# A change to a kernel

A Trainium2 kernel in Tile for eight cores. Each change is traced through the code before it is run; then its result is given, and at the end why.

## The inputs

From the reference program:

~~~python
D_MODEL = 2048
BATCH = 1
SEQ = 1024
DEPTH = 1
MIX_WIDTH = D_MODEL
DA_HEADS = 8
DA_HEAD_DIM = 64
DA_WIDTH = DA_HEADS * 2 * DA_HEAD_DIM
GDN_HEADS = 8
GDN_HEAD_DIM = 128
GDN_WIDTH = GDN_HEADS * GDN_HEAD_DIM
CONV_K = 4
GDN_CHUNK = 64
Q_BLOCK = 128
REL_BUCKETS = 32
REL_MAX_DIST = 128
RMS_EPS = 1e-6
NEG_INF = -1e30
IN_COLS = 4 * DA_WIDTH + 4 * GDN_WIDTH + 2 * GDN_HEADS
kernel_name = "hymba_diffattn_gdn_hybrid"
_drawn_inputs = setup_float32
def setup_float32(seed: int = 0) -> dict:
    key = jax.random.key(0)
    ks = jax.random.split(key, 16)
    f32 = jnp.float32
    x = jax.random.normal(ks[0], (BATCH, SEQ, D_MODEL), f32)
    norm_w = 1.0 + 0.02 * jax.random.normal(ks[1], (DEPTH, D_MODEL), f32)
    w_in = jax.random.normal(ks[2], (DEPTH, D_MODEL, IN_COLS), f32) * (D_MODEL ** -0.5)
    w_out = jax.random.normal(ks[3], (DEPTH, MIX_WIDTH, D_MODEL), f32) * (MIX_WIDTH ** -0.5)
    lambda_q1 = 0.1 * jax.random.normal(ks[4], (DEPTH, DA_HEAD_DIM), f32)
    lambda_k1 = 0.1 * jax.random.normal(ks[5], (DEPTH, DA_HEAD_DIM), f32)
    lambda_q2 = 0.1 * jax.random.normal(ks[6], (DEPTH, DA_HEAD_DIM), f32)
    lambda_k2 = 0.1 * jax.random.normal(ks[7], (DEPTH, DA_HEAD_DIM), f32)
    da_subln_w = 1.0 + 0.02 * jax.random.normal(ks[8], (DEPTH, 2 * DA_HEAD_DIM), f32)
    rel_bias = 0.5 * jax.random.normal(ks[9], (REL_BUCKETS, DA_HEADS), f32)
    conv_w = jax.random.normal(ks[10], (DEPTH, CONV_K, 3 * GDN_WIDTH), f32) * (CONV_K ** -0.5)
    a_log = jnp.log(jax.random.uniform(ks[11], (DEPTH, GDN_HEADS), f32, 1.0, 16.0))
    dt_bias = 0.1 * jax.random.normal(ks[12], (DEPTH, GDN_HEADS), f32)
    gdn_norm_w = 1.0 + 0.02 * jax.random.normal(ks[13], (DEPTH, GDN_HEAD_DIM), f32)
    final_norm_w = 1.0 + 0.02 * jax.random.normal(ks[14], (D_MODEL,), f32)
    return {"x": x, "norm_w": norm_w, "w_in": w_in, "w_out": w_out,
            "lambda_q1": lambda_q1, "lambda_k1": lambda_k1, "lambda_q2": lambda_q2, "lambda_k2": lambda_k2,
            "da_subln_w": da_subln_w, "rel_bias": rel_bias, "conv_w": conv_w, "a_log": a_log,
            "dt_bias": dt_bias, "gdn_norm_w": gdn_norm_w, "final_norm_w": final_norm_w}
def setup_float32(seed=0):
    import zlib
    import numpy as np
    out = dict(_drawn_inputs(seed))
    spreads = {}
    factors = {'norm_w': 3.085,
     'lambda_k1': 5.876,
     'lambda_q2': 6.25,
     'da_subln_w': 8.0,
     'dt_bias': 8.0,
     'gdn_norm_w': 8.0,
     'final_norm_w': 2.785}
    for name, (base, spread) in spreads.items():
        noise = np.random.default_rng([zlib.crc32(name.encode()), seed]).standard_normal(out[name].shape)
        drawn = base * np.exp(spread * noise) if base else spread * noise
        out[name] = __import__('jax').numpy.asarray(drawn.astype(out[name].dtype))
    for name, factor in factors.items():
        out[name] = (out[name] * factor).astype(out[name].dtype)
    return out
def setup_inputs():
    return {k: jnp.asarray(v).astype(jnp.bfloat16) for k, v in setup_float32(0).items()}
~~~

## The kernel

This version passes the check below. Parts that the changes do not touch are left out, as marked.

~~~python
import math
import numpy as np
import ml_dtypes
# ... lines 4 to 10 stand in the diff
ACT = mybir.ActivationFunctionType
AX = mybir.AxisListType
T = 1024
D = 2048
KT = 16
NB = 8
EPS = 1e-6
# ... lines 18 to 24 stand in the diff
        "w_out": (None, None, CORES),
        "rel_bias": (None, CORES),
        "a_log": (None, CORES),
        "dt_bias": (None, CORES),
        "final_norm_w": (CORES,),
    }
def _bucket(n):
    n = np.maximum(n, 0)
    large = 16 + (np.log(np.maximum(n, 16).astype(np.float32) / np.float32(16)) / np.float32(math.log(128 / 16)) * np.float32(16)).astype(np.int32)
    large = np.minimum(large, 31)
    return np.where(n < 16, n, large)
def _consts():
    p = np.arange(128)
    ident = np.eye(128, dtype=np.float32)
# ... lines 39 to 53 left out
def kernel(tc, ins, outs):
# ... lines 55 to 57 left out
    w_out = ins["w_out"][0, :, :]
# ... lines 59 to 61 left out
    cb_d = nc.inline_tensor(cb_np, name="cb_const")
    oh_d = nc.inline_tensor(oh_np, name="oh_const")
    rb_d = nc.dram_tensor("rb_scratch", [1, 1152], BF)
    pid = nc.partition_id()
    import contextlib
    es = contextlib.ExitStack()
    with es:
        const = es.enter_context(tc.sbuf_pool(name="const", bufs=1))
        big = es.enter_context(tc.sbuf_pool(name="big", bufs=1))
        wk = es.enter_context(tc.sbuf_pool(name="wk", bufs=2))
        pst = es.enter_context(tc.psum_pool(name="pst", bufs=2))
        ees = contextlib.ExitStack()
        early = ees.enter_context(tc.sbuf_pool(name="early", bufs=1))
        wv = w_in.rearrange("(k p) c -> p k c", p=128)
        xv = x.rearrange("(b p) d -> p b d", p=128)
        wg = early.tile([128, KT, 384], BF, name="wg")
# ... lines 78 to 112 stand in the diff
        nc.scalar.dma_start(out=vrow[29:30, :], in_=ins["gdn_norm_w"][:, :])
        nc.scalar.dma_start(out=cf[:], in_=cf_d[:, :])
        lamv = const.tile([128, 4, 64], BF, name="lamv")
        for i, n in enumerate(("lambda_q1", "lambda_k1", "lambda_q2", "lambda_k2")):
            nc.scalar.dma_start(out=lamv[:, i, :], in_=ins[n][0:1, :].to_broadcast([128, 64]))
        ad = const.tile([128, 2], BF, name="ad")
        nc.scalar.dma_start(out=ad[:, 0:1], in_=ins["a_log"][:, :].to_broadcast([128, 1]))
        nc.scalar.dma_start(out=ad[:, 1:2], in_=ins["dt_bias"][:, :].to_broadcast([128, 1]))
        fw = const.tile([128, 256], BF, name="fw")
        nc.scalar.dma_start(out=fw[:], in_=ins["final_norm_w"][:].unsqueeze(0).to_broadcast([128, 256]))
        rbt = const.tile([33, 1], BF, name="rbt")
        nc.vector.memset(rbt[:], MASKED)
# ... lines 125 to 174 stand in the diff
            nc.vector.tensor_tensor_reduce(lj[:], lamv[:, 2 * i, :], lamv[:, 2 * i + 1, :], 1.0, 0.0, ALU.mult, ALU.add, lam[:, i:i + 1])
        nc.scalar.activation(lam[:, 0:2], lam[:, 0:2], ACT.Exp)
        nc.vector.tensor_tensor(lam[:, 2:3], lam[:, 1:2], lam[:, 0:1], ALU.subtract)
        nc.vector.tensor_scalar(lam[:, 2:3], lam[:, 2:3], -LAMBDA_INIT, None, ALU.add)
        rbrow = const.tile([1, 1152], BF, name="rbrow")
        for c in range(3):
            rps = pst.tile([1, 384], F32, name="rps", tag="t")
            nc.tensor.matmul(rps[:], lhsT=rbt[:], rhs=oht[:, c * 384:(c + 1) * 384], start=True, stop=True)
            nc.scalar.copy(rbrow[:, c * 384:(c + 1) * 384], rps[:])
        nc.sync.dma_start(out=rb_d[:, :], in_=rbrow[:])
        biast = big.tile([128, T], BF, name="biast")
        src = rb_d[:, :]
        biasr = early.tile([128, T], BF, name="biasr")
        nc.sync.dma_start(out=biasr[:], in_=bass.AP(src.tensor, 0, [[1, 128], [1, T]]))
        for h in range(2):
# ... lines 190 to 204 stand in the diff
        beta = const.tile([128, NB], F32, name="beta")
        sp = const.tile([128, 4, NB], F32, name="sp")
        gdec = const.tile([128, NB], F32, name="gdec")
        nc.scalar.activation(ea[:], ad[:, 0:1], ACT.Exp)
        nc.scalar.activation(beta[:], ab[:, :, 0], ACT.Exp, scale=-1.0)
        nc.vector.tensor_scalar(beta[:], beta[:], 1.0, None, ALU.add)
        nc.vector.reciprocal(beta[:], beta[:])
        nc.vector.tensor_scalar(sp[:, 0, :], ab[:, :, 1], dtb[:], None, ALU.add)
        nc.vector.tensor_scalar(sp[:, 1, :], sp[:, 0, :], 0.0, None, ALU.max)
        nc.scalar.activation(sp[:, 2, :], sp[:, 0, :], ACT.Abs)
        nc.scalar.activation(sp[:, 2, :], sp[:, 2, :], ACT.Exp, scale=-1.0)
        nc.scalar.activation(sp[:, 3, :], sp[:, 2, :], ACT.Ln, bias=1.0)
        nc.vector.tensor_tensor(gdec[:], sp[:, 1, :], sp[:, 3, :], ALU.add)
# ... lines 218 to 251 stand in the diff
                nc.tensor.matmul(gr_ps[:, c, :], lhsT=onesf, rhs=gu[:], start=True, stop=True)
            nc.vector.tensor_copy(glast[:, h * 4:h * 4 + 4], gr_ps[:, :, 127])
            md = early.tile([128, 4, 128], F32, name="md")
            nc.vector.tensor_tensor(md[:], causal.unsqueeze(1).to_broadcast([128, 4, 128]), gr_ps[:], ALU.subtract)
            nc.scalar.activation(eG[:, h * 4:h * 4 + 4, :], gr_ps[:], ACT.Exp)
            for c in range(4):
                nc.scalar.activation(Dm[:, h * 4 + c, :], md[:, c, :], ACT.Exp, bias=gcol[:, h * 4 + c:h * 4 + c + 1])
        expg = const.tile([128, NB], F32, name="expg")
        egl = const.tile([128, NB], F32, name="egl")
        kdf = const.tile([128, NB], F32, name="kdf")
        bge = const.tile([128, NB], F32, name="bge")
        nc.scalar.activation(expg[:], gcol[:], ACT.Exp)
        nc.scalar.activation(egl[:], glast[:], ACT.Exp)
# ... lines 265 to 270 stand in the diff
        for nm, i, sc in (("k", 1, rqk[:, 1, :]), ("q", 0, rqk[:, 0, :]), ("v", 2, beta[:])):
            tp = pst.tile([128, NB, 128], BF, name="tpk", tag="t")
            for c in range(NB):
                nc.tensor.transpose(tp[:, c, :], qkvs[i][:, c * 128:(c + 1) * 128], ident)
            o = big.tile([128, NB, 128], BF, name=f"tok_{nm}")
            nc.vector.tensor_tensor(o[:], tp[:], bcn(sc), ALU.mult)
            tok[nm] = o
        kh, qh, vb = tok["k"], tok["q"], tok["v"]
        hT = {}
        for nm in ("k", "q"):
            tp = pst.tile([128, NB, 128], BF, name="tph", tag="t")
            for c in range(NB):
                nc.tensor.transpose(tp[:, c, :], tok[nm][:, c, :], ident)
            o = big.tile([128, NB, 128], BF, name=f"hT_{nm}")
            nc.scalar.copy(o[:], tp[:])
# ... lines 286 to 299 stand in the diff
            def gp(dt=F32):
                return psB.tile([128, 4, 128], dt, name="gp", tag="gd")
            def st(nm):
                if nm in ("N1T", "N2T", "N3T"):
                    return wk.tile([128, 4, 128], BF, name=nm)
                return wk.tile([128, 4, 128], BF, name="st", bufs=12)
            def mm4(lhs, rhs, dt=F32):
                ps = gp(dt)
                for c in range(4):
                    nc.tensor.matmul(ps[:, c, :], lhsT=lhs[:, c, :], rhs=rhs[:, c, :], start=True, stop=True)
                return ps
            def tr4(a):
                ps = gp(BF)
                for c in range(4):
                    nc.tensor.transpose(ps[:, c, :], a[:, c, :], ident)
                return ps
            def ev(nm, ps, eng):
                o = st(nm)
                if eng == "a":
                    nc.scalar.copy(o[:], ps[:])
                else:
                    nc.vector.tensor_copy(o[:], ps[:])
                return o
            def evadd(nm, ps, a):
                o = st(nm)
                nc.vector.tensor_tensor(o[:], ps[:], a[:], ALU.add)
# ... lines 326 to 332 stand in the diff
            for i, c in enumerate(cs):
                nc.tensor.matmul(kk[:, i, :], lhsT=khT[:, c, :], rhs=khT[:, c, :], start=True, stop=True)
            N = st("N")
            for i, c in enumerate(cs):
                nc.vector.scalar_tensor_tensor(N[:, i, :], kk[:, i, :], nbeta[:, c:c + 1], Dm[:, c, :], ALU.mult, ALU.mult)
            for i, c in enumerate(cs):
                nc.tensor.matmul(qk[:, i, :], lhsT=qhT[:, c, :], rhs=khT[:, c, :], start=True, stop=True)
            qkm = st("qkm")
            nc.vector.tensor_tensor(qkm[:], qk[:], Dm[:, g * 4:g * 4 + 4, :], ALU.mult)
            qkt_ps = tr4(qkm)
            nc.scalar.copy(qkT[:, g * 4:g * 4 + 4, :], qkt_ps[:])
            NT = ev("NT", tr4(N), "a")
            N0, N0T = mask("N0", N, masks[0]), mask("N0T", NT, masksT[0])
            NlT = [None] + [mask(f"N{l}T", NT, masksT[l]) for l in (1, 2, 3)]
            idb = ident.unsqueeze(1).to_broadcast([128, 4, 128])
            Y = st("Y0")
            nc.vector.tensor_tensor(Y[:], N0T[:], idb, ALU.add)
            P, PT = N0, N0T
            for lv in range(3):
# ... lines 352 to 356 left out
                Y = evadd("Y", mm4(P, Y), Y)
            X = ev("X", tr4(Y), "a")
            for l in (1, 2, 3):
                C = ev("C", mm4(NlT[l], X), "a")
                if l < 3:
                    Xn = evadd("Xn", mm4(Y, C), X)
                    Y = evadd("Y", mm4(C, Y), Y)
                    X = Xn
                else:
                    ps = mm4(C, Y)
                    nc.vector.tensor_tensor(YT[:, g * 4:g * 4 + 4, :], ps[:], Y[:], ALU.add)
            ps = gp()
            for i, c in enumerate(cs):
                nc.tensor.matmul(ps[:, i, :], lhsT=kbg[:, c, :], rhs=YT[:, c, :], start=True, stop=True)
            nc.scalar.mul(nwT[:, g * 4:g * 4 + 4, :], ps[:], -1.0)
        qT = big.tile([128, T], BF, name="qT")
        kTt = big.tile([128, T], BF, name="kTt")
        for s, dst in ((0, qT), (1, kTt)):
# ... lines 375 to 392 stand in the diff
            nc.scalar.activation(th[:], ps[:, 128:384], ACT.Tanh, scale=hr[:, b:b + 1])
            gzt = big.tile([128, 256], BF, name=f"gz{b}")
# ... lines 395 to 410 stand in the diff
            nc.gpsimd.tensor_scalar(s1[:, 0:1], s1[:, 0:1], 1.0 / 128, EPS, ALU.mult, ALU.add)
            nc.gpsimd.tensor_tensor(s1[:, 1:2], s1[:, 0:1], neghalf[:, 0:1], ALU.pow)
            nc.gpsimd.tensor_tensor(s1[:, 1:2], s1[:, 1:2], hr[:, b:b + 1], ALU.mult)
            og = wk.tile([128, 128], BF, name="og")
# ... lines 415 to 514 stand in the diff
~~~

## The check

Each version is built for the chip and then run in the instruction-level simulator with its race detector on. The run must end, and the outputs must be finite and agree with the reference within bounds. A version can fail by a data race, a semaphore race, a deadlock, NaN or inf, wrong values, a read of memory that it has not written, or a refusal by the build. The simulator fills memory that was never written with NaN and refuses most reads of bytes that still belong to an earlier tile. Tile gives a tile its slot at its first write; tiles of one tag take their slots in the order in which the code first writes them, while other ready work may be reordered; a deadlock over slots is found when the kernel is built.

## Change 1, to the kernel above

~~~diff
--- before.py
+++ after.py
@@ -4,7 +4,6 @@
 import concourse.bass as bass
 import concourse.tile as tile
 from concourse import mybir
-from concourse.kernels.custom_comms.mesh import tile_mesh_allgather_device
 BF = mybir.dt.bfloat16
 F32 = mybir.dt.float32
 ALU = mybir.AluOpType
@@ -18,7 +17,9 @@
 LAMBDA_INIT = 0.8 - 0.6 * math.exp(-0.3 * 0)
 CORES = ("core_a", "core_b", "hbm")
 GROUPS = [list(range(8))]
-NPIECE = 4
+KL = 4
+NXP = (16 - KL) // 4
+PIECES = [(0, 1), (2, 3), (4, 5), (6,), (7,)]
 MASKED = -1e30
 def input_shard_spec():
     return {
@@ -78,35 +79,45 @@
         wqk = early.tile([128, KT, 256], BF, name="wqk")
         wx = big.tile([128, KT, 384], BF, name="wx")
         wab = early.tile([128, KT, 16], BF, name="wab")
-        xT = [big.tile([128, T], BF, name=f"xT{k}") for k in range(KT)]
-        def wsec(dst, col, sec, k0, k1):
-            nc.sync.dma_start(out=dst[:, k0:k1, col * 128:(col + 1) * 128], in_=wv[:, k0:k1, bass.ds(pid * 128 + sec * 1024, 128)])
+        xT = [big.tile([128, T], BF, name=f"xT{k}") for k in range(KL)]
+        xg = [big.tile([128, 8, 4, 128], BF, name=f"xg{j}") for j in range(NXP)]
+        xo = early.tile([128, D], BF, name="xo")
+        xTo = early.tile([128, KT, 128], BF, name="xTo")
+        def xrhs(kt, h):
+            if kt < KL:
+                return xT[kt][:, h * 512:(h + 1) * 512].rearrange("p (a b) -> p a b", a=4)
+            return xg[(kt - KL) // 4][:, h * 4:(h + 1) * 4, (kt - KL) % 4, :]
+        def xblk(kt, b):
+            if kt < KL:
+                return xT[kt][:, b * 128:(b + 1) * 128]
+            return xg[(kt - KL) // 4][:, b, (kt - KL) % 4, :]
+        def wsec(dst, col, sec, k0, k1, eng=None):
+            (eng or nc.sync).dma_start(out=dst[:, k0:k1, col * 128:(col + 1) * 128], in_=wv[:, k0:k1, bass.ds(pid * 128 + sec * 1024, 128)])
         cb = const.tile([128, 11 * 128], BF, name="cb")
         ident = cb[:, 0:128]
         onesb = cb[:, 128:256]
         masks = [cb[:, 256 + i * 128:384 + i * 128] for i in range(4)]
+        masksT = [cb[:, 768 + i * 128:896 + i * 128] for i in range(4)]
         flip = cb[:, 1280:1408]
-        masksT = [cb[:, 768 + i * 128:896 + i * 128] for i in range(4)]
         cf = const.tile([128, 512], F32, name="cf")
         identf, upperf, onesf, causal = (cf[:, i * 128:(i + 1) * 128] for i in range(4))
-        nc.scalar.dma_start(out=cb[:], in_=cb_d[:, :])
+        nc.sync.dma_start(out=xo[:], in_=x[bass.ds(pid * 128, 128), :])
+        nc.scalar.dma_start(out=cb[:, 0:128], in_=cb_d[:, 0:128])
         vrow = const.tile([32, 128], BF, name="vrow")
         nc.vector.memset(vrow[:], 0.0)
         nc.scalar.dma_start(out=vrow[0:16, :], in_=ins["norm_w"][0, :].rearrange("(k p) -> k p", p=128))
         xps = []
-        for kp in range(8):
-            xp = early.tile([128, NB, 256], BF, name="xp", bufs=4)
+        for kp in range(KL // 2):
+            xp = early.tile([128, NB, 256], BF, name="xp", bufs=KL // 2)
             nc.sync.dma_start(out=xp[:], in_=xv[:, :, kp * 256:(kp + 1) * 256])
             xps.append(xp)
-            if kp % 2 == 0:
-                for s in range(3):
-                    wsec(wg, s, 4 + s, kp * 2, kp * 2 + 4)
-        nc.sync.dma_start(out=wab[:], in_=wv[:, :, 8192:8208])
-        for s in range(2):
-            wsec(wqk, s, s, 0, KT)
-        wsec(wx, 0, 2, 0, KT)
-        wsec(wx, 1, 3, 0, KT)
-        wsec(wx, 2, 7, 0, KT)
+            for s in range(3):
+                wsec(wg, s, 4 + s, kp * 2, kp * 2 + 2)
+        nc.scalar.dma_start(out=cb[:, 128:], in_=cb_d[:, 128:])
+        nc.scalar.dma_start(out=wab[:], in_=wv[:, :, 8192:8208])
+        for k0 in range(KL, KT, 4):
+            for s in range(3):
+                wsec(wg, s, 4 + s, k0, k0 + 4)
         for s in range(3):
             nc.scalar.dma_start(out=vrow[16 + 4 * s:20 + 4 * s, :], in_=ins["conv_w"][0, :, bass.ds(pid * 128 + s * 1024, 128)])
         nc.scalar.dma_start(out=vrow[28:29, :], in_=ins["da_subln_w"][:, :])
@@ -125,50 +136,79 @@
         nc.scalar.dma_start(out=rbt[0:32, :], in_=ins["rel_bias"][:, :])
         oht = early.tile([33, 1152], BF, name="oht")
         nc.scalar.dma_start(out=oht[:], in_=oh_d[:, :])
+        for s in range(2):
+            wsec(wqk, s, s, 0, KT)
+        wsec(wx, 0, 2, 0, KT)
+        wsec(wx, 1, 3, 0, KT)
+        wsec(wx, 2, 7, 0, KT)
         neghalf = const.tile([128, 16], F32, name="neghalf")
         nc.gpsimd.memset(neghalf[:], -0.5)
-        vt_ps = pst.tile([128, 32], BF, name="vt_ps", tag="t")
-        nc.tensor.transpose(vt_ps[:], vrow[:], ident[0:32, 0:32])
         vt = const.tile([128, 32], F32, name="vt")
-        nc.vector.tensor_copy(vt[:], vt_ps[:])
-        nc.vector.tensor_scalar(vt[:, 28:29], vt[:, 28:29], 1.0 - LAMBDA_INIT, None, ALU.mult)
-        ss = const.tile([128, NB, 8], F32, name="ss")
-        sqj = wk.tile([128, 256], BF, name="sqj")
-        qkv_pre = []
-        with tc.psum_pool(name="psA", bufs=1) as psA:
+        vt_ps = pst.tile([128, 16], BF, name="vt_ps", tag="t")
+        nc.tensor.transpose(vt_ps[:], vrow[0:16, :], ident[0:16, 0:16])
+        nc.vector.tensor_copy(vt[:, 0:16], vt_ps[:])
+        sqo = early.tile([128, D], BF, name="sqo")
+        rown = const.tile([128, 4], F32, name="rown")
+        nc.scalar.activation(sqo[:], xo[:], ACT.Square, accum_out=rown[:, 0:1])
+        nc.vector.tensor_scalar(rown[:, 1:2], rown[:, 0:1], 1.0 / D, EPS, ALU.mult, ALU.add)
+        nc.gpsimd.tensor_tensor(rown[:, 2:3], rown[:, 1:2], neghalf[:, 0:1], ALU.pow)
+        arecv = const.tile([128, 8, 6], BF, name="arecv")
+        asend = const.tile([128, 8, 6], BF, name="asend")
+        with tc.collective(replica_groups=GROUPS, shared_outs=[t[:] for t in xg] + [arecv[:]], sems=NXP + 1) as cc:
+            for j in list(range(NXP)) + [-1]:
+                k0 = KL + 4 * j
+                tp = pst.tile([128, 4, 128], BF, name="tpo", tag="t")
+                for k in range(4):
+                    nc.tensor.transpose(tp[:, k, :], xo[:, (k0 + k) * 128:(k0 + k + 1) * 128], ident)
+                nc.vector.tensor_tensor(xTo[:, k0:k0 + 4, :], tp[:], vt[:, k0:k0 + 4].unsqueeze(2).to_broadcast([128, 4, 128]), ALU.mult)
+                if j >= 0:
+                    inc = cc.remote_dma_broadcast_einops(xg[j][:], xTo[:, k0:k0 + 4, :], remote_sem=cc.sems[j], repeat="R p k t -> S p R k t")
+                    cc.wait_inc(cc.sems[j], inc, acquire=[xg[j][:]])
+            qkv_pre = []
+            psA_cm = tc.psum_pool(name="psA", bufs=1)
+            psA = psA_cm.__enter__()
             acc = [[psA.tile([128, 512], F32, name=f"acc{s}{h}") for h in range(2)] for s in range(3)]
-            for kt in range(KT):
+            def p1(kt):
+                for s in range(3):
+                    for h in range(2):
+                        nc.tensor.matmul(acc[s][h][:].rearrange("p (a b) -> p a b", a=4), lhsT=wg[:, kt, s * 128:(s + 1) * 128], rhs=xrhs(kt, h), start=kt == 0, stop=kt == KT - 1)
+            for kt in range(KL):
                 xp = xps[kt // 2]
-                if kt % 2 == 0:
-                    for b in range(NB):
-                        nc.scalar.activation(sqj[:], xp[:, b, :], ACT.Square, accum_out=ss[:, b, kt // 2:kt // 2 + 1])
                 tp = pst.tile([128, T], BF, name="tp", tag="t")
                 for b in range(NB):
                     nc.tensor.transpose(tp[:, b * 128:(b + 1) * 128], xp[:, b, (kt % 2) * 128:(kt % 2 + 1) * 128], ident)
                 nc.vector.tensor_scalar(xT[kt][:], tp[:], vt[:, kt:kt + 1], None, ALU.mult)
-                for s in range(3):
-                    for h in range(2):
-                        nc.tensor.matmul(acc[s][h][:], lhsT=wg[:, kt, s * 128:(s + 1) * 128], rhs=xT[kt][:, h * 512:(h + 1) * 512], start=kt == 0, stop=kt == KT - 1)
-            ssum = const.tile([128, NB], F32, name="ssum")
-            nc.vector.tensor_reduce(ssum[:], ss[:], axis=AX.X, op=ALU.add)
-            nc.vector.tensor_scalar(ssum[:], ssum[:], 1.0 / D, EPS, ALU.mult, ALU.add)
-            rstd = const.tile([128, NB], F32, name="rstd")
-            nc.gpsimd.tensor_tensor(rstd[:], ssum[:], neghalf[:, 0:NB], ALU.pow)
-            rstd_bc = early.tile([128, T], F32, name="rstd_bc")
-            for h in range(2):
-                rb_ps = pst.tile([128, 512], F32, name="rb_ps", tag="t")
-                for c in range(4):
-                    dg = wk.tile([128, 128], F32, name="dg")
-                    nc.vector.tensor_scalar(dg[:], identf, rstd[:, h * 4 + c:h * 4 + c + 1], None, ALU.mult)
-                    nc.tensor.matmul(rb_ps[:, c * 128:(c + 1) * 128], lhsT=onesf, rhs=dg[:], start=True, stop=True)
-                nc.scalar.copy(rstd_bc[:, h * 512:(h + 1) * 512], rb_ps[:])
-            for s in range(3):
-                pre = early.tile([128, T + 3], BF, name=f"pre{s}")
-                nc.gpsimd.memset(pre[:, 0:3], 0.0)
-                for h in range(2):
-                    nc.vector.tensor_tensor(pre[:, 3 + h * 512:3 + (h + 1) * 512], acc[s][h][:], rstd_bc[:, h * 512:(h + 1) * 512], ALU.mult)
-                qkv_pre.append(pre)
-        psB = es.enter_context(tc.psum_pool(name="psB", bufs=2))
+                p1(kt)
+            p1(KL)
+            abo_ps = pst.tile([128, 16], F32, name="abo_ps", tag="t")
+            for kt in range(KT):
+                nc.tensor.matmul(abo_ps[:], lhsT=xTo[:, kt, :], rhs=wab[:, kt, :], start=kt == 0, stop=kt == KT - 1)
+            abo = const.tile([128, 8, 3], F32, name="abo")
+            nc.vector.tensor_scalar(abo[:, :, 0:2], abo_ps[:].rearrange("p (j h) -> p h j", j=2), rown[:, 2:3], None, ALU.mult)
+            nc.vector.tensor_copy(abo[:, :, 2:3], rown[:, 2:3].unsqueeze(1).to_broadcast([128, 8, 1]))
+            nc.vector.tensor_copy(asend[:, :, 0:3], abo[:])
+            nc.vector.tensor_tensor(asend[:, :, 3:6], abo[:], asend[:, :, 0:3], ALU.subtract)
+            inc = cc.remote_dma_broadcast_einops(arecv[:], asend[:], remote_sem=cc.sems[NXP], rearrange="R p S f -> S p R f")
+            cc.wait_inc(cc.sems[NXP], inc, acquire=[arecv[:]])
+        for kt in range(KL + 1, KT):
+            p1(kt)
+        abr = const.tile([128, NB, 3], F32, name="abr")
+        nc.vector.tensor_tensor(abr[:], arecv[:, :, 0:3], arecv[:, :, 3:6], ALU.add)
+        ab = abr[:, :, 0:2]
+        rstd = const.tile([128, NB], F32, name="rstd")
+        nc.vector.tensor_copy(rstd[:], abr[:, :, 2])
+        vt_ps2 = pst.tile([128, 32], BF, name="vt_ps2", tag="t")
+        nc.tensor.transpose(vt_ps2[:], vrow[:], ident[0:32, 0:32])
+        nc.vector.tensor_copy(vt[:, 16:32], vt_ps2[:, 16:32])
+        nc.vector.tensor_scalar(vt[:, 28:29], vt[:, 28:29], 1.0 - LAMBDA_INIT, None, ALU.mult)
+        rstd_bc = early.tile([128, T], F32, name="rstd_bc")
+        for h in range(2):
+            rb_ps = pst.tile([128, 512], F32, name="rb_ps", tag="t")
+            for c in range(4):
+                dg = wk.tile([128, 128], F32, name="dg")
+                nc.vector.tensor_scalar(dg[:], identf, rstd[:, h * 4 + c:h * 4 + c + 1], None, ALU.mult)
+                nc.tensor.matmul(rb_ps[:, c * 128:(c + 1) * 128], lhsT=onesf, rhs=dg[:], start=True, stop=True)
+            nc.scalar.copy(rstd_bc[:, h * 512:(h + 1) * 512], rb_ps[:])
         lam = const.tile([128, 4], F32, name="lam")
         lj = const.tile([128, 64], F32, name="lj")
         for i in range(2):
@@ -190,15 +230,6 @@
             fps = pst.tile([128, 512], F32, name="fps", tag="t")
             nc.tensor.matmul(fps[:], lhsT=flip, rhs=biasr[:, h * 512:(h + 1) * 512], start=True, stop=True)
             nc.scalar.copy(biast[:, h * 512:(h + 1) * 512], fps[:])
-        ab_ps = psB.tile([128, NB, 2], F32, name="ab_ps", tag="gd")
-        wab_l = early.tile([128, KT, 2], BF, name="wab_l")
-        wabv = wab[:].rearrange("p k (j h) -> p k j h", h=8)
-        nc.gpsimd.tensor_copy(wab_l[:], wabv[:, :, :, bass.ds(pid, 1)].squeeze(3))
-        for b in range(NB):
-            for kt in range(KT):
-                nc.tensor.matmul(ab_ps[:, b, :], lhsT=xT[kt][:, b * 128:(b + 1) * 128], rhs=wab_l[:, kt, :], start=kt == 0, stop=kt == KT - 1)
-        ab = const.tile([128, NB, 2], F32, name="ab")
-        nc.vector.tensor_tensor(ab[:], ab_ps[:], rstd[:].unsqueeze(2).to_broadcast([128, NB, 2]), ALU.mult)
         ea = const.tile([128, 1], F32, name="ea")
         dtb = const.tile([128, 1], F32, name="dtb")
         nc.vector.tensor_copy(dtb[:], ad[:, 1:2])
@@ -218,34 +249,15 @@
         nc.vector.tensor_scalar(gdec[:], gdec[:], ea[:], -1.0, ALU.mult, ALU.mult)
         nbeta = const.tile([128, NB], F32, name="nbeta")
         nc.vector.tensor_scalar(nbeta[:], beta[:], -1.0, None, ALU.mult)
-        qkvs = []
-        for s in range(3):
-            y = early.tile([128, T], F32, name="convy")
-            pre = qkv_pre[s]
-            nc.vector.tensor_scalar(y[:], pre[:, 0:T], vt[:, 16 + 4 * s:17 + 4 * s], None, ALU.mult)
-            for j in range(1, 4):
-                nc.vector.scalar_tensor_tensor(y[:], pre[:, j:j + T], vt[:, 16 + 4 * s + j:17 + 4 * s + j], y[:], ALU.mult, ALU.add)
-            o = early.tile([128, T], BF, name=f"silu{s}")
-            nc.scalar.activation(o[:], y[:], ACT.Silu)
-            qkvs.append(o)
-        st_ps = psB.tile([128, 3, NB], F32, name="st_ps", tag="gd")
-        for i in range(2):
-            sq = early.tile([128, T], BF, name="sqqk")
-            nc.gpsimd.tensor_tensor(sq[:], qkvs[i][:], qkvs[i][:], ALU.mult)
-            for c in range(NB):
-                nc.tensor.matmul(st_ps[:, i, c:c + 1], lhsT=sq[:, c * 128:(c + 1) * 128], rhs=onesb[:, 0:1], start=True, stop=True)
-        nc.tensor.matmul(st_ps[:, 2, :], lhsT=upperf, rhs=gdec[:], start=True, stop=True)
-        rqk = const.tile([128, 2, NB], F32, name="rqk")
+        gc_ps = pst.tile([128, NB], F32, name="gc_ps", tag="t")
+        nc.tensor.matmul(gc_ps[:], lhsT=upperf, rhs=gdec[:], start=True, stop=True)
         gcol = const.tile([128, NB], F32, name="gcol")
-        nc.vector.tensor_scalar(rqk[:], st_ps[:, 0:2, :], EPS, None, ALU.add)
-        nc.vector.tensor_copy(gcol[:], st_ps[:, 2, :])
-        nc.gpsimd.tensor_tensor(rqk[:], rqk[:], neghalf[:].rearrange("p (a b) -> p a b", a=2), ALU.pow)
-        nc.vector.tensor_scalar(rqk[:, 0, :], rqk[:, 0, :], 128.0 ** -0.5, None, ALU.mult)
+        nc.vector.tensor_copy(gcol[:], gc_ps[:])
         Dm = big.tile([128, NB, 128], BF, name="Dm")
         eG = big.tile([128, NB, 128], BF, name="eG")
         glast = const.tile([128, NB], F32, name="glast")
         for h in range(2):
-            gr_ps = psB.tile([128, 4, 128], F32, name="gr_ps", tag="gd")
+            gr_ps = pst.tile([128, 4, 128], F32, name="gr_ps", tag="t")
             for c in range(4):
                 gu = wk.tile([128, 128], F32, name="gu")
                 nc.gpsimd.tensor_scalar(gu[:], upperf, gdec[:, h * 4 + c:h * 4 + c + 1], None, ALU.mult)
@@ -265,6 +277,34 @@
         nc.vector.tensor_tensor(kdf[:], glast[:], gcol[:], ALU.subtract)
         nc.scalar.activation(kdf[:], kdf[:], ACT.Exp)
         nc.vector.tensor_tensor(bge[:], beta[:], expg[:], ALU.mult)
+        for s in range(3):
+            pre = early.tile([128, T + 3], BF, name=f"pre{s}")
+            nc.gpsimd.memset(pre[:, 0:3], 0.0)
+            for h in range(2):
+                nc.vector.tensor_tensor(pre[:, 3 + h * 512:3 + (h + 1) * 512], acc[s][h][:], rstd_bc[:, h * 512:(h + 1) * 512], ALU.mult)
+            qkv_pre.append(pre)
+        psA_cm.__exit__(None, None, None)
+        psB = es.enter_context(tc.psum_pool(name="psB", bufs=2, reuse_waits="tile"))
+        qkvs = []
+        for s in range(3):
+            y = early.tile([128, T], F32, name="convy")
+            pre = qkv_pre[s]
+            nc.vector.tensor_scalar(y[:], pre[:, 0:T], vt[:, 16 + 4 * s:17 + 4 * s], None, ALU.mult)
+            for j in range(1, 4):
+                nc.vector.scalar_tensor_tensor(y[:], pre[:, j:j + T], vt[:, 16 + 4 * s + j:17 + 4 * s + j], y[:], ALU.mult, ALU.add)
+            o = early.tile([128, T], BF, name=f"silu{s}")
+            nc.scalar.activation(o[:], y[:], ACT.Silu)
+            qkvs.append(o)
+        st_ps = psB.tile([128, 2, NB], F32, name="st_ps", tag="gd")
+        for i in range(2):
+            sq = early.tile([128, T], BF, name="sqqk")
+            nc.gpsimd.tensor_tensor(sq[:], qkvs[i][:], qkvs[i][:], ALU.mult)
+            for c in range(NB):
+                nc.tensor.matmul(st_ps[:, i, c:c + 1], lhsT=sq[:, c * 128:(c + 1) * 128], rhs=onesb[:, 0:1], start=True, stop=True)
+        rqk = const.tile([128, 2, NB], F32, name="rqk")
+        nc.vector.tensor_scalar(rqk[:], st_ps[:], EPS, None, ALU.add)
+        nc.gpsimd.tensor_tensor(rqk[:], rqk[:], neghalf[:].rearrange("p (a b) -> p a b", a=2), ALU.pow)
+        nc.vector.tensor_scalar(rqk[:, 0, :], rqk[:, 0, :], 128.0 ** -0.5, None, ALU.mult)
         def bcn(col):
             return col.unsqueeze(2).to_broadcast([128, NB, 128])
         tok = {}
@@ -286,14 +326,14 @@
             hT[nm] = o
         khT, qhT = hT["k"], hT["q"]
         kbg = big.tile([128, NB, 128], BF, name="kbg")
-        kdec = big.tile([128, NB, 128], BF, name="kdec")
-        qgT = big.tile([128, NB, 128], BF, name="qgT")
+        kdec = kh
+        qgT = eG
         for c in range(NB):
             nc.gpsimd.tensor_scalar(kbg[:, c, :], kh[:, c, :], bge[:, c:c + 1], None, ALU.mult)
             nc.gpsimd.tensor_scalar(kdec[:, c, :], kh[:, c, :], kdf[:, c:c + 1], None, ALU.mult)
         nc.gpsimd.tensor_tensor(qgT[:], qhT[:], eG[:], ALU.mult)
-        YT = big.tile([128, NB, 128], BF, name="YT")
-        nwT = big.tile([128, NB, 128], BF, name="nwT")
+        YT = big.tile([128, NB, 128], BF, name="YT", tag="tok_q")
+        nwT = big.tile([128, NB, 128], BF, name="nwT", tag="hT_k")
         qkT = big.tile([128, NB, 128], BF, name="qkT")
         for g in range(2):
             cs = list(range(g * 4, g * 4 + 4))
@@ -326,7 +366,7 @@
                 return o
             def mask(nm, a, m):
                 o = st(nm)
-                nc.vector.tensor_tensor(o[:], a[:], m.unsqueeze(1).to_broadcast([128, 4, 128]), ALU.mult)
+                nc.gpsimd.tensor_tensor(o[:], a[:], m.unsqueeze(1).to_broadcast([128, 4, 128]), ALU.mult)
                 return o
             kk = gp()
             qk = gp()
@@ -375,18 +415,27 @@
             for h in range(2):
                 ps = psB.tile([128, 512], F32, name="pqk", tag="pj")
                 for kt in range(KT):
-                    nc.tensor.matmul(ps[:], lhsT=wqk[:, kt, s * 128:(s + 1) * 128], rhs=xT[kt][:, h * 512:(h + 1) * 512], start=kt == 0, stop=kt == KT - 1)
+                    nc.tensor.matmul(ps[:].rearrange("p (a b) -> p a b", a=4), lhsT=wqk[:, kt, s * 128:(s + 1) * 128], rhs=xrhs(kt, h), start=kt == 0, stop=kt == KT - 1)
                 if s == 0:
                     nc.vector.scalar_tensor_tensor(dst[:, h * 512:(h + 1) * 512], ps[:], 0.125, rstd_bc[:, h * 512:(h + 1) * 512], ALU.mult, ALU.mult)
                 else:
                     nc.vector.tensor_tensor(dst[:, h * 512:(h + 1) * 512], ps[:], rstd_bc[:, h * 512:(h + 1) * 512], ALU.mult)
+        ees.close()
+        late = es.enter_context(tc.sbuf_pool(name="late", bufs=2, reuse_waits="tile"))
+        wo = late.tile([128, KT, 256], BF, name="wo", bufs=1)
+        xres = late.tile([128, NB, 256], BF, name="xres", bufs=1)
+        nc.sync.dma_start(out=wo[:], in_=w_out.rearrange("(k p) c -> p k c", p=128))
+        nc.sync.dma_start(out=xres[:], in_=xv[:, :, bass.ds(pid * 256, 256)])
+        gathg = [late.tile([128, 8, 512], BF, name=f"gathg{i}", bufs=1) for i in range(2)]
+        gathd = [late.tile([128, 8, len(p) * 128], BF, name=f"gathd{i}", bufs=1) for i, p in enumerate(PIECES)]
+        yall = [late.tile([128, 8, len(p) * 258], BF, name=f"yall{i}", bufs=1) for i, p in enumerate(PIECES)]
         hr = const.tile([128, NB], F32, name="hr")
         nc.vector.tensor_scalar(hr[:], rstd[:], 0.5, None, ALU.mult)
         vda, gz = [], []
-        for b in range(NB):
+        def project(b):
             ps = psB.tile([128, 384], F32, name="pvz", tag="pj")
             for kt in range(KT):
-                nc.tensor.matmul(ps[:], lhsT=xT[kt][:, b * 128:(b + 1) * 128], rhs=wx[:, kt, :], start=kt == 0, stop=kt == KT - 1)
+                nc.tensor.matmul(ps[:], lhsT=xblk(kt, b), rhs=wx[:, kt, :], start=kt == 0, stop=kt == KT - 1)
             v = big.tile([128, 128], BF, name=f"vda{b}")
             nc.scalar.activation(v[:], ps[:, 0:128], ACT.Copy, scale=rstd[:, b:b + 1])
             th = wk.tile([128, 256], F32, name="th")
@@ -395,16 +444,7 @@
             nc.vector.scalar_tensor_tensor(gzt[:], th[:], 1.0, ps[:, 128:384], ALU.add, ALU.mult)
             vda.append(v)
             gz.append(gzt)
-        ees.close()
-        late = es.enter_context(tc.sbuf_pool(name="late", bufs=2))
-        wo = late.tile([128, KT, 256], BF, name="wo", bufs=1)
-        xres = late.tile([128, NB, 256], BF, name="xres", bufs=1)
-        nc.scalar.dma_start(out=xres[:], in_=xv[:, :, bass.ds(pid * 256, 256)])
-        nc.scalar.dma_start(out=wo[:], in_=w_out.rearrange("(k p) c -> p k c", p=128))
-        PB = NB // NPIECE
-        SW = PB * 256 + 2 * PB
-        mine = [None] * NPIECE
-        def epilogue(o_ps, b, col, which):
+        def epilogue(o_ps, b, col, which, dst):
             jk = wk.tile([128, 128], BF, name="jk")
             s1 = wk.tile([128, 2], F32, name="eps_s")
             nc.scalar.activation(jk[:], o_ps[:], ACT.Square, accum_out=s1[:, 0:1])
@@ -415,100 +455,125 @@
             nc.vector.scalar_tensor_tensor(og[:], o_ps[:], s1[:, 1:2], gz[b][:, which * 128:(which + 1) * 128], ALU.mult, ALU.mult)
             tp = pst.tile([128, 128], BF, name="otp", tag="t")
             nc.tensor.transpose(tp[:], og[:], ident)
-            nc.vector.tensor_scalar(mine[b // PB][:, which, (b % PB) * 128:(b % PB + 1) * 128], tp[:], vt[:, col:col + 1], None, ALU.mult)
-        S = wk.tile([128, 128], F32, name="S")
-        Sb = None
-        yh = [None] * NB
-        if True:
+            nc.scalar.activation(dst, tp[:], ACT.Copy, scale=vt[:, col:col + 1])
+        state = {}
+        def gdn(b, dst):
+            S, Sb = state.get("S"), state.get("Sb")
+            vn_ps = psB.tile([128, 128], F32, name="vn_ps", tag="gd")
+            nc.tensor.matmul(vn_ps[:], lhsT=YT[:, b, :], rhs=vb[:, b, :], start=True, stop=b == 0)
+            if b:
+                nc.tensor.matmul(vn_ps[:], lhsT=nwT[:, b, :], rhs=Sb[:], start=False, stop=True)
+            vn = wk.tile([128, 128], BF, name="vn")
+            nc.vector.tensor_copy(vn[:], vn_ps[:])
+            if b < NB - 1:
+                kv = psB.tile([128, 128], F32, name="kv", tag="gd")
+                nc.tensor.matmul(kv[:], lhsT=kdec[:, b, :], rhs=vn[:], start=True, stop=True)
+                Sbn = wk.tile([128, 128], BF, name="Sb")
+                Sn = wk.tile([128, 128], F32, name="S")
+                if b:
+                    nc.vector.scalar_tensor_tensor(Sbn[:], S[:], egl[:, b:b + 1], kv[:], ALU.mult, ALU.add)
+                    nc.vector.scalar_tensor_tensor(Sn[:], S[:], egl[:, b:b + 1], kv[:], ALU.mult, ALU.add)
+                else:
+                    nc.vector.tensor_copy(Sbn[:], kv[:])
+                    nc.vector.tensor_copy(Sn[:], kv[:])
+                state["S"], state["Sb"] = Sn, Sbn
+            og_ps = psB.tile([128, 128], F32, name="og_ps", tag="gd")
+            if b:
+                nc.tensor.matmul(og_ps[:], lhsT=qgT[:, b, :], rhs=Sb[:], start=True, stop=False)
+            nc.tensor.matmul(og_ps[:], lhsT=qkT[:, b, :], rhs=vn[:], start=b == 0, stop=True)
+            epilogue(og_ps, b, 29, 1, dst)
+        def attend(b, dst):
+            n = (b + 1) * 128
+            ps_p, dgs = [], []
+            for m in range(2):
+                sb = wk.tile([128, T], F32, name="sb")
+                mx = wk.tile([128, 4], F32, name="mx")
+                pieces = [(c0, min(c0 + 512, n)) for c0 in range(0, n, 512)]
+                for pi, (c0, c1) in enumerate(pieces):
+                    sps = psB.tile([128, 512], F32, name="sps", tag="sc")
+                    nc.tensor.matmul(sps[:, 0:c1 - c0], lhsT=qT[m * 64:(m + 1) * 64, b * 128:(b + 1) * 128], rhs=kTt[m * 64:(m + 1) * 64, c0:c1], start=True, stop=True)
+                    off = T - n
+                    nc.vector.tensor_tensor_reduce(sb[:, c0:c1], sps[:, 0:c1 - c0], biast[:, off + c0:off + c1], -1.0, 3e38 if pi == 0 else mx[:, 0:1], ALU.add, ALU.min, mx[:, pi:pi + 1])
+                pt = wk.tile([128, T], BF, name=f"pt{m}")
+                last = len(pieces) - 1
+                nc.scalar.activation(pt[:, 0:n], sb[:, 0:n], ACT.Exp, scale=-1.0, bias=mx[:, last:last + 1], accum_out=mx[:, 2:3])
+                nc.vector.reciprocal(mx[:, 3:4], mx[:, 2:3])
+                dgb = wk.tile([128, 128], BF, name=f"dgb{m}")
+                if m == 0:
+                    nc.vector.tensor_scalar(dgb[:], ident, mx[:, 3:4], None, ALU.mult)
+                else:
+                    nc.vector.tensor_scalar(dgb[:], ident, mx[:, 3:4], lam[:, 2:3], ALU.mult, ALU.mult)
+                ps_p.append(pt)
+                dgs.append(dgb)
+            at = wk.tile([128, T], BF, name="at")
+            for c0 in range(0, b + 1, 4):
+                c1 = min(c0 + 4, b + 1)
+                aps = pst.tile([128, 512], F32, name="aps", tag="t")
+                for c in range(c0, c1):
+                    for m in range(2):
+                        nc.tensor.matmul(aps[:, (c - c0) * 128:(c - c0 + 1) * 128], lhsT=ps_p[m][:, c * 128:(c + 1) * 128], rhs=dgs[m][:], start=m == 0, stop=m == 1)
+                nc.scalar.copy(at[:, c0 * 128:c1 * 128], aps[:, 0:(c1 - c0) * 128])
+            o_ps = psB.tile([128, 128], F32, name="o_ps", tag="sc")
+            for c in range(b + 1):
+                nc.tensor.matmul(o_ps[:], lhsT=at[:, c * 128:(c + 1) * 128], rhs=vda[c][:], start=c == 0, stop=c == b)
+            epilogue(o_ps, b, 28, 0, dst)
+        with tc.collective(replica_groups=GROUPS, shared_outs=[t[:] for t in gathg + gathd + yall], sems=2 + 2 * len(PIECES)) as cc:
+            nsem = [0]
+            def send(dst, src, pat):
+                sem = cc.sems[nsem[0]]
+                nsem[0] += 1
+                inc = cc.remote_dma_broadcast_einops(dst, src, remote_sem=sem, repeat=pat)
+                cc.wait_inc(sem, inc, acquire=[dst])
+            def outproj(i):
+                blocks = PIECES[i]
+                ysend = late.tile([128, 2 * 258], BF, name="ysend")
+                n = len(blocks)
+                yf = late.tile([128, 2], F32, name="yf")
+                for bb, blk in enumerate(blocks):
+                    ops = psB.tile([128, 256], F32, name="ops", tag="pj")
+                    nc.tensor.matmul(ops[:], lhsT=ident, rhs=xres[:, blk, :], start=True, stop=False)
+                    for r_ in range(8):
+                        nc.tensor.matmul(ops[:], lhsT=gathg[blk // 4][:, r_, (blk % 4) * 128:(blk % 4 + 1) * 128], rhs=wo[:, 8 + r_, :], start=False, stop=False)
+                    for r_ in range(8):
+                        nc.tensor.matmul(ops[:], lhsT=gathd[i][:, r_, bb * 128:(bb + 1) * 128], rhs=wo[:, r_, :], start=False, stop=r_ == 7)
+                    yj = wk.tile([128, 256], BF, name="yj")
+                    nc.scalar.activation(yj[:], ops[:], ACT.Square, accum_out=yf[:, bb:bb + 1])
+                    nc.vector.tensor_tensor(ysend[:, bb * 256:(bb + 1) * 256], ops[:], fw[:], ALU.mult)
+                yl = ysend[:, n * 256:]
+                nc.vector.tensor_copy(yl[:, 0:n], yf[:, 0:n])
+                nc.vector.tensor_tensor(yl[:, n:2 * n], yf[:, 0:n], yl[:, 0:n], ALU.subtract)
+                send(yall[i][:], ysend[:, 0:n * 258], "R p f -> S p R f")
+            def finish(i):
+                blocks = PIECES[i]
+                n = len(blocks)
+                fs = wk.tile([128, 2, 2], F32, name="fs")
+                for bb in range(n):
+                    nc.vector.tensor_reduce(fs[:, 0, bb:bb + 1], yall[i][:, :, n * 256 + bb::n], axis=AX.XY, op=ALU.add)
+                nc.vector.tensor_scalar(fs[:, 0, 0:n], fs[:, 0, 0:n], 1.0 / D, EPS, ALU.mult, ALU.add)
+                nc.gpsimd.tensor_tensor(fs[:, 1, 0:n], fs[:, 0, 0:n], neghalf[:, 0:n], ALU.pow)
+                for bb, blk in enumerate(blocks):
+                    ot = yall[i][:, :, bb * 256:(bb + 1) * 256]
+                    nc.vector.tensor_scalar(ot, ot, fs[:, 1, bb:bb + 1], None, ALU.mult)
+                    nc.sync.dma_start(out=out[blk * 128:(blk + 1) * 128, :].rearrange("p (r c) -> p r c", r=8), in_=ot)
             for b in range(NB):
-                if b % PB == 0:
-                    mine[b // PB] = late.tile([128, 2, PB * 128], BF, name="mine")
-                vn_ps = psB.tile([128, 128], F32, name="vn_ps", tag="gd")
-                nc.tensor.matmul(vn_ps[:], lhsT=YT[:, b, :], rhs=vb[:, b, :], start=True, stop=b == 0)
-                if b:
-                    nc.tensor.matmul(vn_ps[:], lhsT=nwT[:, b, :], rhs=Sb[:], start=False, stop=True)
-                vn = wk.tile([128, 128], BF, name="vn")
-                nc.vector.tensor_copy(vn[:], vn_ps[:])
-                if b < NB - 1:
-                    kv = psB.tile([128, 128], F32, name="kv", tag="gd")
-                    nc.tensor.matmul(kv[:], lhsT=kdec[:, b, :], rhs=vn[:], start=True, stop=True)
-                    Sbn = wk.tile([128, 128], BF, name="Sb")
-                    Sn = wk.tile([128, 128], F32, name="S")
-                    if b:
-                        nc.vector.scalar_tensor_tensor(Sbn[:], S[:], egl[:, b:b + 1], kv[:], ALU.mult, ALU.add)
-                        nc.vector.scalar_tensor_tensor(Sn[:], S[:], egl[:, b:b + 1], kv[:], ALU.mult, ALU.add)
-                    else:
-                        nc.vector.tensor_copy(Sbn[:], kv[:])
-                        nc.vector.tensor_copy(Sn[:], kv[:])
-                og_ps = psB.tile([128, 128], F32, name="og_ps", tag="gd")
-                if b:
-                    nc.tensor.matmul(og_ps[:], lhsT=qgT[:, b, :], rhs=Sb[:], start=True, stop=False)
-                nc.tensor.matmul(og_ps[:], lhsT=qkT[:, b, :], rhs=vn[:], start=b == 0, stop=True)
-                epilogue(og_ps, b, 29, 1)
-                if b < NB - 1:
-                    S, Sb = Sn, Sbn
-                n = (b + 1) * 128
-                ps_p, dgs = [], []
-                for m in range(2):
-                    sb = wk.tile([128, T], F32, name="sb")
-                    mx = wk.tile([128, 4], F32, name="mx")
-                    pieces = [(c0, min(c0 + 512, n)) for c0 in range(0, n, 512)]
-                    for pi, (c0, c1) in enumerate(pieces):
-                        sps = psB.tile([128, 512], F32, name="sps", tag="sc")
-                        nc.tensor.matmul(sps[:, 0:c1 - c0], lhsT=qT[m * 64:(m + 1) * 64, b * 128:(b + 1) * 128], rhs=kTt[m * 64:(m + 1) * 64, c0:c1], start=True, stop=True)
-                        off = T - n
-                        nc.vector.tensor_tensor_reduce(sb[:, c0:c1], sps[:, 0:c1 - c0], biast[:, off + c0:off + c1], -1.0, 3e38 if pi == 0 else mx[:, 0:1], ALU.add, ALU.min, mx[:, pi:pi + 1])
-                    pt = wk.tile([128, T], BF, name=f"pt{m}")
-                    last = len(pieces) - 1
-                    nc.scalar.activation(pt[:, 0:n], sb[:, 0:n], ACT.Exp, scale=-1.0, bias=mx[:, last:last + 1], accum_out=mx[:, 2:3])
-                    nc.vector.reciprocal(mx[:, 3:4], mx[:, 2:3])
-                    dgb = wk.tile([128, 128], BF, name=f"dgb{m}")
-                    if m == 0:
-                        nc.vector.tensor_scalar(dgb[:], ident, mx[:, 3:4], None, ALU.mult)
-                    else:
-                        nc.vector.tensor_scalar(dgb[:], ident, mx[:, 3:4], lam[:, 2:3], ALU.mult, ALU.mult)
-                    ps_p.append(pt)
-                    dgs.append(dgb)
-                at = wk.tile([128, T], BF, name="at")
-                for c0 in range(0, b + 1, 4):
-                    c1 = min(c0 + 4, b + 1)
-                    aps = pst.tile([128, 512], F32, name="aps", tag="t")
-                    for c in range(c0, c1):
-                        for m in range(2):
-                            nc.tensor.matmul(aps[:, (c - c0) * 128:(c - c0 + 1) * 128], lhsT=ps_p[m][:, c * 128:(c + 1) * 128], rhs=dgs[m][:], start=m == 0, stop=m == 1)
-                    nc.scalar.copy(at[:, c0 * 128:c1 * 128], aps[:, 0:(c1 - c0) * 128])
-                o_ps = psB.tile([128, 128], F32, name="o_ps", tag="sc")
-                for c in range(b + 1):
-                    nc.tensor.matmul(o_ps[:], lhsT=at[:, c * 128:(c + 1) * 128], rhs=vda[c][:], start=c == 0, stop=c == b)
-                epilogue(o_ps, b, 28, 0)
-                if b % PB == PB - 1:
-                    i = b // PB
-                    gath = late.tile([128, 8, 2, PB * 128], BF, name="gath")
-                    ysend = late.tile([128, SW], BF, name="ysend")
-                    yall = late.tile([128, 8, SW], BF, name="yall")
-                    tile_mesh_allgather_device(tc, gath[:], mine[i][:], "R p a f -> S p R a f", replica_groups=GROUPS)
-                    yf = late.tile([128, PB], F32, name="yf")
-                    yl = ysend[:, PB * 256:]
-                    for bb in range(PB):
-                        blk = i * PB + bb
-                        ops = psB.tile([128, 256], F32, name="ops", tag="pj")
-                        for kt in range(KT):
-                            nc.tensor.matmul(ops[:], lhsT=gath[:, kt % 8, kt // 8, bb * 128:(bb + 1) * 128], rhs=wo[:, kt, :], start=kt == 0, stop=kt == KT - 1)
-                        y = wk.tile([128, 256], F32, name="y")
-                        nc.vector.tensor_tensor(y[:], ops[:], xres[:, blk, :], ALU.add)
-                        yj = wk.tile([128, 256], BF, name="yj")
-                        nc.scalar.activation(yj[:], y[:], ACT.Square, accum_out=yf[:, bb:bb + 1])
-                        nc.vector.tensor_tensor(ysend[:, bb * 256:(bb + 1) * 256], y[:], fw[:], ALU.mult)
-                    nc.vector.tensor_copy(yl[:, 0:PB], yf[:])
-                    nc.vector.tensor_tensor(yl[:, PB:2 * PB], yf[:], yl[:, 0:PB], ALU.subtract)
-                    tile_mesh_allgather_device(tc, yall[:], ysend[:], "R p f -> S p R f", replica_groups=GROUPS)
-                    for bb in range(PB):
-                        blk = i * PB + bb
-                        fs = wk.tile([128, 2], F32, name="fs")
-                        fsum = yall[:, :, PB * 256 + bb::PB]
-                        nc.vector.tensor_reduce(fs[:, 0:1], fsum, axis=AX.XY, op=ALU.add)
-                        nc.vector.tensor_scalar(fs[:, 0:1], fs[:, 0:1], 1.0 / D, EPS, ALU.mult, ALU.add)
-                        nc.gpsimd.tensor_tensor(fs[:, 1:2], fs[:, 0:1], neghalf[:, 0:1], ALU.pow)
-                        ot = yall[:, :, bb * 256:(bb + 1) * 256]
-                        nc.vector.tensor_scalar(ot, ot, fs[:, 1:2], None, ALU.mult)
-                        nc.sync.dma_start(out=out[blk * 128:(blk + 1) * 128, :].rearrange("p (r c) -> p r c", r=8), in_=ot)
+                project(b)
+                if b % 4 == 0:
+                    mg = late.tile([128, 512], BF, name="mineg")
+                gdn(b, mg[:, (b % 4) * 128:(b % 4 + 1) * 128])
+                if b % 4 == 3:
+                    send(gathg[b // 4][:], mg[:], "R p f -> S p R f")
+                i = next(i for i, p in enumerate(PIECES) if b in p)
+                if b == PIECES[i][0]:
+                    md_ = late.tile([128, 256], BF, name="mined")
+                off = PIECES[i].index(b) * 128
+                attend(b, md_[:, off:off + 128])
+                if b == PIECES[i][-1]:
+                    send(gathd[i][:], md_[:, 0:len(PIECES[i]) * 128], "R p f -> S p R f")
+                    if i:
+                        outproj(i - 1)
+                    if i > 1:
+                        finish(i - 2)
+            n = len(PIECES)
+            outproj(n - 1)
+            finish(n - 2)
+            finish(n - 1)
~~~

### Trace

1. Hunks in order.
 - Imports and constants: the mesh allgather import goes; KL=4, NXP=3, PIECES=[(0,1),(2,3),(4,5),(6,),(7,)].
 - Loads: 16 `xT` become 4 plus `xg[0..2]`; new `xo`, `xTo`; `xp` bufs 4 to 2; DMAs are re-queued.
 - Phase 1: own-block RMS, a first collective (4 semaphores), `psA` held longer, a/b projection on the own block and an exchange through `arecv`.
 - Decay: `gc_ps`, `gr_ps` move to `pst`; conv moves after them; `psB` opens later.
 - Aliases: `kdec = kh`, `qgT = eG`, `YT` on tag `tok_q`, `nwT` on tag `hT_k`.
 - `mask` moves to GpSimd.
 - Tail: `late` opens earlier; per-piece `gathd`, `yall`; per-half `gathg`; second collective with 12 semaphores; functions `project`, `gdn`, `attend`, `outproj`, `finish`.

2. Loads. kp=0 covers k-tiles 0,1 and kp=1 covers 2,3; `wsec(wg, s, 4 + s, kp * 2, kp * 2 + 2)` gives wg 0..3, and the k0 loop 4, 8, 12 gives the rest. `cb[:, 0:128]` is loaded before any identity use, `cb[:, 128:]` afterwards. All of `wg` and `cb` is written.

3. `vt`. Columns 0:16 come from `vrow[0:16, :]` with a 16×16 identity. Columns 16:32 come from `vt_ps2`, read by conv and epilogue only afterwards. Rows 30, 31 hold the memset zero. Closed.

4. First collective. The j loop runs 0, 1, 2, -1, so k0 = 4, 8, 12, 0: all 16 columns of `xTo` are written before `abo_ps` reads them. `xg[j]` is [128,8,4,128], matching "S p R k t". `xrhs(5,1)` is `xg[0][:, 4:8, 1, :]`, shape [128,4,128], matching the rearranged bank. Sends precede `p1(KL)`, and no send depends on a `p1`, so no cycle between cores appears. Semaphores 0..2 serve the pieces and 3 serves `arecv`, one each.

5. a/b exchange. `abo_ps` columns are (j h); the rearrangement gives [p, h, j], scaled by the own rstd `rown[:, 2:3]`. Slice S goes to core S, so `arecv[p, R, :]` is token block R for that core's head. High and low bf16 parts are summed into `abr`. `rstd` is copied from column 2 before its readers. Values agree with the old formula.

6. PSUM banks. `pst` 2 plus `psA` 6 makes 8; after `psA_cm.__exit__`, `psB` has tags gd, sc, pj at 2 each, again 8. The decay tiles between use `pst` only. Closed.

7. `kdec = kh`. For each c, `kbg` reads kh before the in-place write, and the hT transposes read kh earlier. `qgT = eG` multiplies element by element in place; no printed line reads the old eG afterwards. Closed.

8. `nwT` on tag `hT_k`: does the g=0 write need the slot while g=1 still reads khT? It must wait for g=1's kk and qk matmuls. At that point the last g=0 `ps` holds one gd slot. kk takes the other, the four N operations free it, qk takes it, hT_k is released, and the multiply can run. The old `xp` loop likewise wrote tile 4 of 4 slots ahead of the reads of tile 0. An order exists, so no forced deadlock.

9. `mask` on GpSimd: N and NT come from `st`, in SBUF, as do the masks. The Trainium skill's PSUM page forbids GpSimd only PSUM operands; none is here.

10. Space in the tail, in bytes per partition. const is about 10,000. big is 12,288+8,192+24,576+2,048+4,096+6,144+4,096+2,048+2,048+4,096+2,048+4,096 = 75,776. wk is about 48,300. late is wo 8,192, xres 4,096, gathg 16,384, gathd 16,384, yall 33,024, mineg 2,048, mined 1,024, ysend and yf 2,176: 83,328. The sum is about 217,400. The Trainium skill's SBUF page gives about 208 KiB usable, 212,992. That is over by some 4.4 KB, if the builder's limit is that figure. The old early phase sums to about 211,800, which is below it. A real risk of refusal.

11. Tail loop, piece by piece. `gathg[b // 4]` is sent when `b % 4 == 3`, that is at b=3 and b=7 only. `outproj(i - 1)` runs at the last block of piece i.
 - b=1: i=0, none.
 - b=3: gathg[0] is sent, then gathd[1], then `outproj(0)` on blocks 0, 1: gathg[0] was received under its wait. Good.
 - b=5: i=2, `outproj(1)` on blocks 2, 3 reads gathg[0]. Good; `finish(0)` reads yall[0], sent at b=3.
 - b=6: PIECES[3] is (6,), so i=3 and 6 is its last block. gathd[3] is sent, then `outproj(2)` on blocks 4, 5.

12. What does `outproj(2)` read at b=6? `lhsT=gathg[blk // 4][:, r_, (blk % 4) * 128:...]` with blk=4 is `gathg[1]`, columns 0:128 of all eight ranks. Who wrote `gathg[1]`? Only `send(gathg[b // 4][:], mg[:], ...)` with b=7, one trip later. At b=6, `mg` holds GDN blocks 4, 5, 6 and has not been sent. `gathg[1]` is a fresh tile of `late`; no other line writes it.

13. Can reordering rescue it? Tile derives dependencies from the order in the code: the b=6 matmul read precedes the b=7 `acquire=[dst]`, so the later receive is ordered after the read, not before. The wait on that semaphore is traced only at b=7. The read therefore meets bytes without a writer: unwritten, or left from the early pool. With a 4-piece split ending (6,7), `outproj(2)` would have fallen at b=7 behind the send; the split (6,), (7,) moved it.

14. Remaining places. At b=7, `outproj(3)` reads gathg[1] after its send. n=1: `yall[..., 256::1]` has 2 elements, high and low; n=2: `512+bb::2` up to 516 has 2. `ysend[:, 0:n*258]` is fully written. Twelve sends use 2+5+5 semaphores, matching `sems=2 + 2 * len(PIECES)`. In `outproj`, gathg pairs with `wo[:, 8 + r_, :]` and gathd with `wo[:, r_, :]`, as the old kt//8 did.

15. Weighing. The read of `gathg[1]` at b=6 is certain on every schedule, since its only writer follows in the code. The space total is a second fault, dependent on the builder's exact limit, and Tile assigns addresses in scheduling, after tracing has met the unwritten read. Unwritten bytes would also give NaN if the read were let through. The forecast is a failure by a read of memory never written, with a space refusal the next likeliest.

Verdict before the run: it reads memory that it has not written, or goes out of bounds (chance of passing: 4 in 100).

### Result

The version was refused by the build.

~~~text
ValueError: Not enough space for pool "late" with 81.375 kb per partition, max_allocated=0 in MemoryType.SB. There was 76.875 kb per partition left
Pool allocated at kernel.py:487
~~~

## Trying a fix

Step 10 found this: its 83,328 bytes are the 81.375 kb of pool "late", against 76.875 kb left. The repair must free 4.5 kb. Dead `Dm`, `hT_q` and `dg` slots give 5 kb without reusing receive buffers. Step 12's early `gathg[1]` read also needs deferring.

~~~diff
--- before.py
+++ after.py
@@ -260,5 +260,5 @@
             gr_ps = pst.tile([128, 4, 128], F32, name="gr_ps", tag="t")
             for c in range(4):
-                gu = wk.tile([128, 128], F32, name="gu")
+                gu = wk.tile([128, 128], F32, name="gu", tag="dg")
                 nc.gpsimd.tensor_scalar(gu[:], upperf, gdec[:, h * 4 + c:h * 4 + c + 1], None, ALU.mult)
                 nc.tensor.matmul(gr_ps[:, c, :], lhsT=onesf, rhs=gu[:], start=True, stop=True)
@@ -410,6 +410,6 @@
                 nc.tensor.matmul(ps[:, i, :], lhsT=kbg[:, c, :], rhs=YT[:, c, :], start=True, stop=True)
             nc.scalar.mul(nwT[:, g * 4:g * 4 + 4, :], ps[:], -1.0)
-        qT = big.tile([128, T], BF, name="qT")
-        kTt = big.tile([128, T], BF, name="kTt")
+        qT = big.tile([128, T], BF, name="qT", tag="Dm")
+        kTt = big.tile([128, T], BF, name="kTt", tag="hT_q")
         for s, dst in ((0, qT), (1, kTt)):
             for h in range(2):
@@ -556,4 +556,5 @@
                     nc.vector.tensor_scalar(ot, ot, fs[:, 1, bb:bb + 1], None, ALU.mult)
                     nc.sync.dma_start(out=out[blk * 128:(blk + 1) * 128, :].rearrange("p (r c) -> p r c", r=8), in_=ot)
+            nout = 0
             for b in range(NB):
                 project(b)
@@ -570,8 +571,9 @@
                 if b == PIECES[i][-1]:
                     send(gathd[i][:], md_[:, 0:len(PIECES[i]) * 128], "R p f -> S p R f")
-                    if i:
-                        outproj(i - 1)
-                    if i > 1:
-                        finish(i - 2)
+                    while nout < i and PIECES[nout][-1] < (b + 1) // 4 * 4:
+                        outproj(nout)
+                        if nout:
+                            finish(nout - 1)
+                        nout += 1
             n = len(PIECES)
             outproj(n - 1)
~~~

`qT` and `kTt` save 4,096 bytes, `gu` 1,024, so 81.875 kb stands against 81.375. Both aliases are written after the last reads of `Dm` and `qhT` in the code. `outproj(2)` moves to b=7, behind the send into `gathg[1]`; twelve sends remain. The margin is only 0.5 kb, and slot order, collective handling or reused early space may hide another fault. The balance favours a pass. Chance of passing: 72 in 100.

The patched version passed the check.

The pass confirms that the patched version fits and that its values agree with the reference; it was not run on a chip. The patch cures the refusal for the check and keeps the change. `qT` and `kTt` give up an overlap, as they now wait for the last readers of `Dm` and `hT_q`. `outproj(2)` moves to b=7; no run tested that hunk alone. The `st` scratch in `wk`, dead before `late` opens, is another place to save.

## Why change 1 failed

The build adds up the pools that are open together, as the message shows: at `late`, `early` is the only SBUF pool that has closed, and `const`, `big` and `wk` still count. Before the change `gath` and `yall` shared two slots each over four pieces, which bounded the tail. The second fault has its own rule: a declared wait holds only accesses later in the code, so `outproj` must stand after the send that announces its buffer.

On a chip. The build refuses this version, so no program exists and nothing reaches a chip.

The trace in hindsight. Step 10 did the right sum, its `late` total exact and its excess about 200 bytes low, then step 15 ranked it second. The claim there, "Tile assigns addresses in scheduling, after tracing has met the unwritten read", proves nothing by its second half: no printed line has tracing refuse that read. The build must succeed before the simulator can meet any read, so a total above the limit should have come first.

Steps 11 and 12 rightly found the early read of `gathg[1]`, though no run showed its effect. Step 13 goes too far with "the later receive is ordered after the read": `cc.wait_inc` makes this core's later accesses of `gathg[1]` wait for the count, and no printed line holds back a peer's push until this core's read at b=6 is done. The read is therefore unordered against that push, and for the slices that peers push step 15's certainty that it meets unwritten bytes on every schedule does not follow. Step 4's "Sends precede `p1(KL)`" holds for the three `xg` sends only: the `arecv` send follows `p1(KL)` in the code, though no cycle arises, since no `xg` send needs `arecv`. The patched version lacks the early read: its `while` condition holds `outproj(2)` back until b=7, after the send into `gathg[1]`.

To carry over. When a change makes per-piece receive buffers resident, add the new pool to every pool still open at that point, and look for tags in a long-lived pool that are already dead and can be shared. A total over the limit ranks before any fault that needs a built program.
